# A change to a kernel

A Trainium2 kernel in raw Bass. Each change is traced through the code before it is run; then its result is given, and at the end why.

## The inputs

From the reference program:

~~~python
D_MODEL = 1024
BATCH = 1
SEQ = 2048
DEPTH = 1
HEAD_DIM = 64
N_HEADS_A = 8
N_HEADS_B = 8
WIDTH_A = N_HEADS_A * HEAD_DIM
WIDTH_B = N_HEADS_B * HEAD_DIM
MIX_WIDTH = WIDTH_A + WIDTH_B
IN_SIZES = (WIDTH_A, WIDTH_A, WIDTH_A, WIDTH_B, WIDTH_B, WIDTH_B, MIX_WIDTH)
IN_COLS = sum(IN_SIZES)
DILATED_CONFIGS = ((128, 1), (512, 4), (2048, 16))
BLK = 128
N_BUCKETS = 32
MAX_DISTANCE = 2048
LN_EPS = 1e-5
DEEPNORM_ALPHA = (2.0 * DEPTH) ** 0.25
DEEPNORM_BETA = (8.0 * DEPTH) ** -0.25
kernel_name = "hybrid_dilated_stickbreaking_deepnorm"
_drawn_inputs = setup_inputs
def setup_inputs(seed: int = 0) -> dict:
    key = jax.random.key(seed)
    ks = jax.random.split(key, 10)
    x = jax.random.normal(ks[0], (BATCH, SEQ, D_MODEL), jnp.float32)
    ln0_g = 1.0 + 0.02 * jax.random.normal(ks[1], (D_MODEL,), jnp.float32)
    ln0_b = 0.02 * jax.random.normal(ks[2], (D_MODEL,), jnp.float32)
    col_scale = np.ones((IN_COLS,), np.float32)
    offs = np.concatenate([[0], np.cumsum(IN_SIZES)])
    col_scale[offs[2]:offs[3]] = DEEPNORM_BETA
    col_scale[offs[5]:offs[6]] = DEEPNORM_BETA
    w_in = (jax.random.normal(ks[3], (DEPTH, D_MODEL, IN_COLS), jnp.float32)
            * (D_MODEL ** -0.5) * jnp.asarray(col_scale))
    w_out = (jax.random.normal(ks[4], (DEPTH, MIX_WIDTH, D_MODEL), jnp.float32)
             * (MIX_WIDTH ** -0.5) * DEEPNORM_BETA)
    b_out = 0.02 * jax.random.normal(ks[5], (DEPTH, D_MODEL), jnp.float32)
    ln_g = 1.0 + 0.02 * jax.random.normal(ks[6], (DEPTH, D_MODEL), jnp.float32)
    ln_b = 0.02 * jax.random.normal(ks[7], (DEPTH, D_MODEL), jnp.float32)
    rel_bias = 0.5 * jax.random.normal(ks[8], (N_BUCKETS, N_HEADS_A), jnp.float32)
    return {"x": x, "ln0_g": ln0_g, "ln0_b": ln0_b, "w_in": w_in, "w_out": w_out,
            "b_out": b_out, "ln_g": ln_g, "ln_b": ln_b, "rel_bias": rel_bias}
def setup_inputs(seed=0):
    import zlib
    import numpy as np
    out = dict(_drawn_inputs(seed))
    spreads = {}
    factors = {'ln0_b': 2.73, 'b_out': 3.228, 'ln_g': 2.74, 'ln_b': 2.868, 'rel_bias': 8.0}
    for name, (base, spread) in spreads.items():
        noise = np.random.default_rng([zlib.crc32(name.encode()), seed]).standard_normal(out[name].shape)
        drawn = base * np.exp(spread * noise) if base else spread * noise
        out[name] = __import__('jax').numpy.asarray(drawn.astype(out[name].dtype))
    for name, factor in factors.items():
        out[name] = (out[name] * factor).astype(out[name].dtype)
    return out
~~~

## The kernel

This version passes the check below. Parts that the changes do not touch are left out, as marked.

~~~python
from contextlib import ExitStack
import numpy as np
import concourse.bass as bass
from concourse import mybir
F32 = mybir.dt.float32
F32R = mybir.dt.float32r
ALU = mybir.AluOpType
ACT = mybir.ActivationFunctionType
T = 2048
D = 1024
DH = 64
HEADS = 8
# ... lines 13 to 16 left out
KD = D // P
TB = T // P
CH = 512
NCH = T // CH
# ... lines 21 to 62 left out
class Memory:
# ... lines 64 to 66 left out
    def sb(self, name, shape, dtype=F32):
        return self.stack.enter_context(self.nc.sbuf_tensor(name, shape, dtype))
    def ps(self, name, shape=(P, CH)):
        return self.stack.enter_context(self.nc.psum_tensor(name, list(shape), F32))
    def ring(self, name, n, shape, dtype=F32):
        return [self.sb(f"{name}{i}", shape, dtype) for i in range(n)]
    def banks(self, name, n):
        return [self.ps(f"{name}{i}") for i in range(n)]
    def sems(self, name, n):
        return [self.sem(f"{name}{i}") for i in range(n)]
    def sem(self, name):
        self.semaphores.append(self.stack.enter_context(self.nc.semaphore(name)))
        return self.semaphores[-1]
# ... lines 80 to 93 stand in the diff
    STEPS = 2 * KD
    ST_SLOTS, T_SLOTS, V_SLOTS = 3, 2, 2
    K_OF = list(range(KD)) + [k for j in range(HALF) for k in (j, HALF + j)]
    A11, A12, S4, S2, S1, S3, A22 = range(PRODUCTS)
    OPERAND = ((0, 0), (0, HALF), (1, HALF), (2, HALF), (2, 0), (3, 0), (3, HALF))
    BANK = (0, 1, 2, 3, 0, 1, 3)
    T2_, T1_, T3_, T4_ = range(4)
# ... lines 101 to 107 stand in the diff
        for i in range(PAIRS):
            a, b = FIRST_TILE[i], FIRST_TILE[i] + 1
            RESULTS += [(a, 2 * p), (a, 2 * p + 1), (b, 2 * p), (b, 2 * p + 1)]
    KIND = [TILES[t][0] for t, _ in RESULTS]
    PER_PASS = 2 * LEAD + 4 * PAIRS
    C11, C12, C21, C22 = range(4)
    WHOLE = {C11: SUM11, C12: SUM12, C21: SUM21, C22: SUM22}
    PAIR_KIND = [TILES[FIRST_TILE[i]][0] for i in range(PAIRS)]
# ... lines 116 to 126 left out
    for n, kind in enumerate(KIND):
        pair = (n % PER_PASS - 2 * LEAD) // 4
# ... lines 129 to 136 left out
    def result(p, i, c):
        return PER_PASS * p + 2 * LEAD + 4 * i + c
    def early(p, chunk, t):
        return PER_PASS * p + LEAD * chunk + t
    def led(p, s, t):
        return p * (STEPS * LEAD + PRODUCTS * PAIRS) + s * LEAD + t + 1
    def made(p, i, r):
        return p * (STEPS * LEAD + PRODUCTS * PAIRS) + STEPS * LEAD + PRODUCTS * i + r + 1
# ... lines 145 to 152 left out
        elif i in VALUE_PAIRS:
            turns = (i, 5), (i + 1, 2), (i + 1, 3), (i + 1, 4)
        else:
            turns = (i, 5 if i - 1 in VALUE_PAIRS else 4), (i, 6), (i + 1, 1), (i + 1, 2)
        for c, turn in enumerate(turns):
            TURN.setdefault(turn, []).append((i, c))
    def lead_split(p, t):
        return p * (LEAD + PRODUCTS * PAIRS) + t + 1
# ... lines 161 to 167 stand in the diff
            if p == 0:
                return 0
            p, e = p - 1, e + 2 * LEAD + PRODUCTS * PAIRS
        if e < 2 * LEAD:
            return led(p, STEPS - 1 if e % 2 else STEPS - 2, e // 2)
        i, r = divmod(e - 2 * LEAD, PRODUCTS)
        return made(p, i, r)
    with ExitStack() as stack:
        m = Memory(nc, stack)
        x_even = m.ring("x_sb", QB, [P, D])
        w_hi = m.sb("w_hi", [P, RING * HALF, P], F32R)
        w_lo = m.sb("w_lo", [P, RING * HALF, P], F32R)
# ... lines 180 to 208 left out
        lead_loaded, raw_loaded, s_done = m.sems("lead_loaded", LEAD), m.sems("raw_loaded", 2), m.sem("s_done")
        w_hi_done, w_split = m.sem("w_hi_done"), m.sem("w_split")
        used, p1_copied, sum_done = m.sem("used"), m.sem("p1_copied"), m.sem("front_sum_done")
# ... lines 212 to 217 left out
        H_PIECES, H_STEP = 16, HALF // 2
# ... lines 219 to 222 left out
        def w_block(p, e):
            s = slot_of(p, e) * HALF
            return slice(s, s + HALF)
        def f_tile(p, i, c):
            return F[{C11: 0, C21: 1 + i % 2, C12: 3, C22: 4}[c]]
        def source(n):
            p, rest = divmod(n, PER_PASS)
            if rest < 2 * LEAD:
                chunk, t = divmod(rest, LEAD)
                return (EVEN_BANKS, ODD_BANKS)[chunk][t][:], (used, led(p, KD * (chunk + 1) - 1, t))
            i, c = divmod(rest - 2 * LEAD, 4)
            return f_tile(p, i, c), (sum_done, summed(p, i, WHOLE[c]))
        def values_ready(n):
            p, rest = divmod(n, PER_PASS)
            i, c = divmod(rest - 2 * LEAD, 4)
            return sum_done, summed(p, i, WHOLE[c])
        def toe_row(c):
            return lead_raw[c // 2].rearrange("p k c -> p (k c)")[0:N_BUCKETS + 1, CH * (c % 2):CH * (c % 2) + TOE]
        def toe_result(c):
            return lead_raw[2 + c // 2].rearrange("p k c -> p (k c)")[0:HEADS, CH * (c % 2):CH * (c % 2) + TOE]
# ... lines 243 to 246 left out
        def store(sp, n):
            t, ch = RESULTS[n]
            kind, row, j = TILES[t]
            cols = slice(ch * CH, (ch + 1) * CH)
# ... lines 251 to 283 left out
        def _(sp):
            def load_x(n):
                sp.dma_start(x_tile(n)[:], x[n * P:(n + 1) * P, :]).then_inc(x_loaded[n % (2 * QB)], 16)
            def load_lead(t):
                sp.dma_start(lead_raw[t], w_tiles[t]).then_inc(lead_loaded[t], 16)
            def load_raw(i, t):
                sp.dma_start(raw[t], w_tiles[FIRST_TILE[i] + t]).then_inc(raw_loaded[t], 16)
# ... lines 291 to 296 left out
            for t in range(LEAD):
# ... lines 298 to 302 left out
            for p in range(PASSES):
# ... lines 304 to 310 left out
                for t in range(LEAD):
                    store(sp, early(p, 0, t))
                for i in range(PAIRS):
                    for r in range(PRODUCTS):
                        if i == 0 and r in (1, 2, 4, 6):
                            store(sp, early(p, 1, (1, 2, 4, 6).index(r)))
                        if i < 2 and r == 1:
                            sp.wait_ge(s_done, 4 * (PAIRS * p + i + 1))
                            sp.wait_ge(w_split, block_split(p, i, A12))
                            load_raw(i + 1, 0)
                        if r == (4 if i == 0 else 2) and i + 1 < PAIRS:
                            sp.wait_ge(w_split, block_split(p, i, A22))
                            load_raw(i + 1, 1)
                        if r == 6 and 0 < i and i + 2 < PAIRS:
                            sp.wait_ge(s_done, 4 * (PAIRS * p + i + 2))
                            sp.wait_ge(w_split, block_split(p, i + 1, A12))
                            load_raw(i + 2, 0)
                        for done, c in TURN.get((i, r - 1) if r else (i - 1, PRODUCTS - 1), ()):
                            store(sp, result(p, done, c))
                        if p == 0:
# ... lines 331 to 336 left out
                            if i == PAIRS - 2 and r == 3:
                                sp.wait_ge(toe_sent, 16 * 3)
                                for t in range(LEAD):
                                    load_lead(t)
                            if i == PAIRS - 1 and r == 0:
                                sp.wait_ge(s_done, 4 * PAIRS)
                                sp.wait_ge(w_split, block_split(0, PAIRS - 1, A12))
                                load_x(2 * QB)
                            if i == PAIRS - 1 and r == 2:
                                sp.wait_ge(w_split, block_split(0, PAIRS - 1, S3))
# ... lines 347 to 397 left out
        def _(pe):
# ... lines 399 to 423 left out
            def lead(p, s):
                chunk, k = s // KD, K_OF[s]
                pe.wait_ge(lo_done, STEPS * p + s + 1)
                for t in range(LEAD):
                    if s == 0:
                        pe.wait_ge(w_split, lead_split(p, t))
                    if s % KD == 0:
                        lead_bank(p, chunk, t)
                    wk = slot_of(p, 2 * t + k // HALF) * HALF + k % HALF
                    bank = (EVEN_BANKS, ODD_BANKS)[chunk][t]
                    pe.matmul(bank[:], w_hi[:, wk, :], h_hi[chunk][:, k, :], start=s % KD == 0, stop=False)
                    pe.matmul(bank[:], w_hi[:, wk, :], h_lo[chunk][:, k, :], start=False, stop=False)
                    pe.matmul(bank[:], w_lo[:, wk, :], h_hi[chunk][:, k, :], start=False, stop=s % KD == KD - 1) \
# ... lines 437 to 446 left out
            def product(p, i, r):
                pe.wait_ge(w_split, block_split(p, i, r))
                product_bank(p, i, r)
                h, first_k = OPERAND[r]
                bank, ws = acc[BANK[r]], slot_of(p, 2 * LEAD + PRODUCTS * i + r) * HALF
                for j in range(HALF):
                    if i == 0 and r in T_OF:
                        pe.wait_ge(t_lo_done, 4 * HALF * p + HALF * T_OF[r] + j + 1)
                    if p + 1 < PASSES and i == PAIRS - 1 and r == PRODUCTS - 1 and j >= HALF - T_SLOTS:
                        transposes(p + 1, j - (HALF - T_SLOTS))
                    pe.matmul(bank[:], w_hi[:, ws + j, :], h_hi[h][:, first_k + j, :],
                              start=j == 0, stop=False)
                    pe.matmul(bank[:], w_hi[:, ws + j, :], h_lo[h][:, first_k + j, :], start=False, stop=False)
                    last = pe.matmul(bank[:], w_lo[:, ws + j, :], h_hi[h][:, first_k + j, :], start=False, stop=j == HALF - 1)
                last.then_inc(used, 1)
            def transpose_values(n):
# ... lines 463 to 466 left out
                else:
                    p, rest = divmod(n, PER_PASS)
                    pe.wait_ge(*values_ready(n))
                    src = f_tile(p, *divmod(rest - 2 * LEAD, 4))
                if v >= V_SLOTS:
                    pe.wait_ge(second_done, V_RESULTS[v - V_SLOTS] + 1)
                if n == result(n // PER_PASS, VALUE_PAIRS[0], C11):
                    pe.wait_ge(second_done, early(n // PER_PASS, 1, LEAD - 1) + 1)
# ... lines 475 to 481 left out
            for p in range(PASSES):
# ... lines 483 to 489 left out
                for i in range(PAIRS):
                    for r in range(PRODUCTS):
# ... lines 492 to 504 left out
                            toeplitz(2)
        @block.scalar
        def _(act):
            with nc.allow_non_contiguous_dma("two short vectors"):
                act.dma_start(g_col[:], ln_g.rearrange("(k p) -> p k", p=P)).then_inc(col_loaded, 16)
                act.dma_start(b_col[:], ln_b.rearrange("(k p) -> p k", p=P)).then_inc(col_loaded, 16)
            def high_lead(p, t):
# ... lines 512 to 519 stand in the diff
                    src = raw[r == A22][:, 0:HALF, :] if r == A11 else raw[r == A22][:, HALF:KD, :]
                else:
                    act.wait_ge(s_done, 4 * (PAIRS * p + i) + SUM_ORDER.index(r) + 1)
                    src = sums[r].rearrange("p (k c) -> p k c", k=HALF)
                if p > 0 or i > 0 or r != A11:
                    act.wait_ge(used, emptied(p, 2 * LEAD + PRODUCTS * i + r))
                act.activation(w_hi[:, w_block(p, 2 * LEAD + PRODUCTS * i + r), :], src, ACT.Copy).then_inc(w_hi_done, 1)
            def produce(p, s):
# ... lines 528 to 532 left out
                if p > 0 and s == HALF:
                    act.wait_ge(used, made(p - 1, PAIRS - 1, PRODUCTS - 1))
# ... lines 535 to 538 left out
                act.activation(h_hi[chunk][:, k, :], whole, ACT.Copy).then_inc(hi_done, 1)
            def high_t(p, j, which):
# ... lines 541 to 545 left out
                act.activation(h_hi[tile][:, k + j, :], full[tile - 2][:, k + j, :], ACT.Copy).then_inc(t_hi_done, 1)
            def copy_p1(p, i):
# ... lines 548 to 550 left out
                act.activation(p1, acc[0][:], ACT.Copy).then_inc(p1_copied, 1)
            def first(n):
# ... lines 553 to 555 left out
                if kind in ("vb", "va"):
                    v = V_INDEX[n]
                    act.wait_ge(vtp_done, v + 1)
                    if kind == "va":
                        act.activation(st_hi(n)[:, 0:CH // 2], vtp[v % V_SLOTS][:, 0:CH // 2], ACT.Copy) \
# ... lines 561 to 564 left out
                    act.activation(dst[:, :, 0:DH], src, ACT.Copy).then_inc(first_done, 1)
# ... lines 566 to 569 left out
                if kind == "qk":
                    act.activation(hi.bitcast(F32R), src, ACT.Copy).then_inc(first_done, 1)
# ... lines 572 to 582 left out
            for p in range(PASSES):
                for s in range(STEPS):
                    c = s - KD
                    if c == 1:
                        first(early(p, 0, 0))
                        first(early(p, 0, 1))
                    if p == 0 or s > 1:
                        produce(p, s)
                    if p == 0 and s == 0:
                        for t in range(1, LEAD):
                            high_lead(0, t)
                    if p > 0 and s == 0:
                        first(result(p - 1, PAIRS - 1, C21))
                    if p > 0 and s == 1:
                        first(result(p - 1, PAIRS - 1, C22))
                    if c in (4, 6):
                        first(early(p, 0, c // 2))
# ... lines 600 to 605 left out
                for i in range(PAIRS):
                    for r in range(PRODUCTS):
                        if r == 1:
                            copy_p1(p, i)
                        if i == 0:
                            if r == 0:
# ... lines 612 to 614 left out
                                first(early(p, 1, 0))
                                high_t(p, HALF - 1, T1_)
                            if r == 1:
# ... lines 618 to 620 left out
                                first(early(p, 1, 1))
                            if r == 2:
                                high_block(p, 0, S1)
                            if r == 3:
                                high_block(p, 0, A22)
                                first(early(p, 1, 2))
                            if r == 4:
                                high_block(p, 0, S3)
                            if r == 5:
                                first(early(p, 1, 3))
# ... lines 631 to 651 left out
                        for done, c in TURN.get((i, r), ()):
                            first(result(p, done, c))
                        for c in TOE_TURN.get((i, r), ()) if p == 0 else ():
                            act.wait_ge(toe_mm, c + 1)
                            act.activation(toe_result(c), toe_ps[c][0:HEADS, 0:TOE], ACT.Copy,
# ... lines 657 to 660 left out
            first(result(PASSES - 1, PAIRS - 1, C21))
        @block.vector
        def _(dve):
# ... lines 664 to 667 left out
                    last = dve.bn_stats(stats[n % 2][:, 6 * half:6 * half + 6],
                                        x_tile(n)[:, half * CH:(half + 1) * CH])
                last.then_inc(stats_done, 1)
                dve.wait_ge(stats_done, n + 1)
                dve.bn_aggr(mv[:, n, :], stats[n % 2][:]).then_inc(mv_done, 1)
            def normalise(n):
                dve.wait_ge(rstd_done, n + 1)
                dve.tensor_scalar(x_tile(n)[:], x_tile(n)[:], mv[:, n, 0:1],
# ... lines 676 to 684 stand in the diff
                    src = raw[r == A22][:, 0:HALF, :] if r == A11 else raw[r == A22][:, HALF:KD, :]
                else:
                    src = sums[r].rearrange("p (k c) -> p k c", k=HALF)
                s = w_block(p, 2 * LEAD + PRODUCTS * i + r)
                dve.tensor_tensor(w_lo[:, s, :], src, w_hi[:, s, :].bitcast(F32), ALU.subtract).then_inc(w_split, 1)
            def low_h(p, s):
                chunk, k = s // KD, K_OF[s]
                dve.wait_ge(hi_done, STEPS * p + s + 1)
                whole = full[(k < HALF) == (chunk == 1)][:, k, :]
                dve.tensor_tensor(h_lo[chunk][:, k, :], whole, h_hi[chunk][:, k, :].bitcast(F32),
                                  ALU.subtract).then_inc(lo_done, 1)
            def t1(p, j):
                b11, b12 = full[0][:, j, :], full[1][:, j, :]
                dve.wait_ge(lo_done, STEPS * p + KD + 2 * j + 1)
                dve.tensor_tensor(b11, b12, b11, ALU.subtract).then_inc(t13_done, 1)
            def t3(p, j):
# ... lines 701 to 703 left out
                dve.tensor_tensor(b12, b22, b12, ALU.subtract).then_inc(t13_done, 1)
            def t2(p, j):
                b22, t1_ = full[0][:, HALF + j, :], full[0][:, j, :]
                dve.wait_ge(t13_done, 2 * (HALF * p + j) + 2)
                dve.tensor_tensor(b22, b22, t1_, ALU.subtract).then_inc(t24_done, 1)
            def t4(p, j):
                b21, t2_ = full[1][:, HALF + j, :], full[0][:, HALF + j, :]
                dve.wait_ge(t24_done, 2 * (HALF * p + j) + 1)
                dve.tensor_tensor(b21, b21, t2_, ALU.subtract).then_inc(t24_done, 1)
            def weigh(p, i, which):
# ... lines 714 to 716 left out
                if which == S3:
                    for t in range(2):
                        dve.wait_ge(raw_loaded[t], 16 * (PAIRS * p + i + 1))
                    if i > 0:
                        dve.wait_ge(w_split, block_split(p, i - 1, S3))
                    dve.tensor_tensor(sums[S3], a11, a21, ALU.subtract).then_inc(s_done, 1)
# ... lines 723 to 725 left out
                elif which == S2:
                    dve.wait_ge(s_done, n + 2)
                    dve.tensor_tensor(sums[S2], sums[S1], a11, ALU.subtract).then_inc(s_done, 1)
                else:
                    dve.wait_ge(s_done, n + 3)
                    dve.tensor_tensor(sums[S4], a12, sums[S2], ALU.subtract).then_inc(s_done, 1)
            def low_t(p, j, which):
# ... lines 733 to 736 left out
                dve.tensor_tensor(h_lo[tile][:, k + j, :], full[tile - 2][:, k + j, :],
                                  h_hi[tile][:, k + j, :].bitcast(F32), ALU.subtract).then_inc(t_lo_done, 1)
# ... lines 739 to 753 left out
            def differences(n):
                t, ch = RESULTS[n]
                p, rest = divmod(n, PER_PASS)
                f, j, u = f_tile(p, *divmod(rest - 2 * LEAD, 4)), TILES[t][2], V_VB.index(n)
# ... lines 758 to 762 left out
                else:
                    before = V_VB.index(RESULTS.index((t, ch - 1)))
                    dve.wait_ge(vend_done, before + 1)
                    dve.tensor_tensor(tin[u % 2][:, 0:1], vend[:, j, ch * QB - 1:ch * QB], f[:, 0:1], ALU.subtract)
                dve.tensor_copy(vend[:, j, ch * QB:(ch + 1) * QB], f[:, P - 1:CH:P]).then_inc(vend_done, 1)
                dve.tensor_tensor(tin[u % 2][:, 1:CH], f[:, 0:CH - 1], f[:, 1:CH], ALU.subtract).then_inc(tin_done, 1)
            def second(n):
                kind = KIND[n]
                dve.wait_ge(first_done, n + 1)
                if kind in ("vb", "va"):
# ... lines 773 to 779 left out
                    dve.tensor_tensor(dst[:, :, DH:2 * DH].bitcast(F32R), src, dst[:, :, 0:DH],
                                      ALU.subtract).then_inc(second_done, 1)
# ... lines 782 to 784 left out
                if kind == "qk":
                    last = dve.tensor_tensor(lo.bitcast(F32R), src, hi, ALU.subtract)
# ... lines 787 to 792 left out
            for p in range(PASSES):
                for s in range(STEPS):
                    c = s - KD
                    if c == 1:
                        second(early(p, 0, 0))
                        second(early(p, 0, 1))
                    if p == 0 or s > 1:
                        low_h(p, s)
                    if p == 0 and s == 0:
                        for t in range(1, LEAD):
                            low_lead(0, t)
                    if p > 0 and s == 0:
                        combine(p - 1, PAIRS - 1, SUM21)
                        second(result(p - 1, PAIRS - 1, C21))
                    if p > 0 and s == 1:
                        second(result(p - 1, PAIRS - 1, C22))
# ... lines 809 to 825 left out
                    if c in (4, 6):
                        second(early(p, 0, c // 2))
# ... lines 828 to 833 left out
                for i in range(PAIRS):
                    last_of_pass = p + 1 < PASSES and i == PAIRS - 1
                    for r in range(PRODUCTS):
# ... lines 837 to 848 left out
                        if i == 0:
                            if r == 0:
                                low_block(p, 0, A12)
                                low_block(p, 0, S4)
                                second(early(p, 1, 0))
                                t4(p, HALF - 1)
                                low_t(p, HALF - 1, T2_)
                            if r == 1:
                                low_block(p, 0, S2)
                                second(early(p, 1, 1))
# ... lines 859 to 864 left out
                            if r == 3:
                                low_block(p, 0, A22)
                                second(early(p, 1, 2))
# ... lines 868 to 873 left out
                            if r == 5:
# ... lines 875 to 877 left out
                                second(early(p, 1, 3))
# ... lines 879 to 908 left out
                        for done, c in TURN.get((i, r), ()):
                            second(result(p, done, c))
# ... lines 911 to 920 left out
            second(result(PASSES - 1, PAIRS - 1, C21))
        return FrontEnd(m.semaphores, close, settle, last_first, last_second, (w_split, PASSES * (LEAD + PRODUCTS * PAIRS)), used,
# ... lines 923 to 929 left out
        self.used, self.made = used, made
        self.sums, self.vend_stored, self.stores = sums, vend_stored, stores
class StickEnd:
    def __init__(self, close, stored, banks, results, values):
        self.close, self.stored = close, stored
        self.banks, self.results = banks, results
        self.values = values
class HeadTiles:
    QK_LOADS = 5
    FIRST_LOADS = NCH * QK_LOADS
# ... lines 940 to 942 left out
        last = h_last[:].rearrange("p k c -> p (k c)")
# ... lines 944 to 969 left out
    def load_qk(self, sp, qk_hi_d, qk_lo_d, head, par, loaded, cols=slice(0, T)):
# ... lines 971 to 981 left out
def stick_phase(nc, block, front, heads, a_stored, y_stored, h_hi, h_lo, w_tiles, h_d, qk_hi_d, qk_lo_d, gate_d, dv_d, vend_d,
                toe_d, mask, ident, y_d):
    QB_STEPS = NCH * (NCH + 1) // 2 * QB
    UNITS = [(h, g, c) for h in range(HEADS) for g in range(NCH) for c in range(g, -1, -1)]
    STEPS = len(UNITS) * QB
    GROUPS = HEADS * NCH
    LAST = [QB * n + QB - 1 for n, (h, g, c) in enumerate(UNITS) if c == 0]
    TRANSPOSE_LAG, HIGH_LAG, LOW_LAG, VALUES_LAG = 8, 8, 8, 11
    W_SLOTS, Z_SLOTS, T_SLOTS, PART_SLOTS, Q_SLOTS = 12, 2, 2, 4, 3
    Q_ROW, K_ROW = 2 * WIDTH, 3 * WIDTH
    CHUNKS = (2, 3, 0, 1)
    A_GROUPS = A_TILES * NCH
    A_STEPS = A_GROUPS * KD * 3
    FIRST = KD * 3
    H_PIECES = 4
# ... lines 997 to 1018 left out
    DEALT = deal()
    A_END = [next(s for s in range(STEPS) if DEALT[s] >= (a + 1) * KD * 3) for a in range(A_GROUPS)]
    FIRST_FREE = next(n for n in range(GROUPS) if LAST[n] > A_END[A_TILES * (NCH - 1) - 1])
    def a_group(a):
        kind, row, _ = TILES[W_TILES + a % A_TILES]
        return kind, row, CHUNKS[a // A_TILES]
# ... lines 1025 to 1027 left out
    with ExitStack() as stack:
        m = Memory(nc, stack)
        wa_hi1, wa_lo1 = m.sb("wa_hi1", [P, KD, P], F32R), m.sb("wa_lo1", [P, KD, P], F32R)
        W = m.ring("W", W_SLOTS, [P, CH])
# ... lines 1032 to 1045 left out
        k_both.append(m.sb("kb_both0", [P, T], F32R))
# ... lines 1047 to 1057 left out
        k_loaded = [m.sems(f"kb{par}_loaded", NCH) for par in range(2)]
        dv_loaded = [m.sems(f"dv{par}_loaded", NCH) for par in range(2)]
# ... lines 1060 to 1069 left out
        def store_y(sp, n):
            h, g = divmod(n, NCH)
# ... lines 1072 to 1074 left out
        def store_a(sp, a):
            kind, row, ch = a_group(a)
            cols = slice(ch * CH, (ch + 1) * CH)
# ... lines 1078 to 1088 left out
        def _(sp):
            def load_k(h, c):
                if h >= 2:
                    sp.wait_ge(z_done, QB_STEPS * (h - 1))
                cols = slice(c * CH, (c + 1) * CH)
# ... lines 1094 to 1098 left out
            def load_q(n):
                if n >= Q_SLOTS:
                    sp.wait_ge(z_done, LAST[n - Q_SLOTS] + 1)
                h, g = divmod(n, NCH)
                row, cols = Q_ROW + h * DH, slice(g * CH, (g + 1) * CH)
# ... lines 1104 to 1112 left out
            def load_gate(n):
                if n >= 2:
                    sp.wait_ge(y_done, n - 1)
                h, g = divmod(n, NCH)
                sp.dma_start(gate[n % 2][:], gate_d[WIDTH + h * DH:WIDTH + (h + 1) * DH, g * CH:(g + 1) * CH]) \
                    .then_inc(gate_loaded[n % 2], 16)
            def load_wa(a):
                if a >= 2:
                    sp.wait_ge(wa_split, a - 1)
                sp.dma_start(wa_raw[a % 2][:], w_tiles[W_TILES + a % A_TILES]).then_inc(wa_loaded[a % 2], 16)
            def load_h(ch, piece):
                sp.wait_ge(a_done, A_TILES * (ch - 1))
                part, piece = divmod(piece, H_PIECES)
                ks = slice(piece * KD // H_PIECES, (piece + 1) * KD // H_PIECES)
                tile = (h_hi, h_lo)[part][ch % 2]
# ... lines 1128 to 1134 stand in the diff
                    heads.load_qk(sp, qk_hi_d, qk_lo_d, 0, 0, heads.first_loaded, slice(ch * CH, (ch + 1) * CH))
            def load_first_bias():
                heads.load_bias(sp, toe_d, 0, 0)
            later = {}
            def plan(s, what, *args):
                later.setdefault(s, []).append((what, args))
            plan(2, load_dv, 0, 1)
            plan(6, load_k, 0, 3)
            plan(6, load_dv, 0, 2)
            plan(8, load_dv, 0, 3)
            for c in range(NCH):
                plan(10 + 6 * c, load_k, 1, c)
                plan(13 + 6 * c, load_dv, 1, c)
            for h in range(2, HEADS):
                for c in range(NCH):
                    plan(QB_STEPS * (h - 1) + 2 + c, load_k, h, c)
                    plan(QB_STEPS * (h - 1) + VALUES_LAG + 2 + c, load_dv, h, c)
            for n in range(GROUPS):
                if n + Q_SLOTS < GROUPS:
                    plan(LAST[n] + 1, load_q, n + Q_SLOTS)
                if n + 1 < GROUPS:
                    plan(LAST[n] + VALUES_LAG + 4, store_y, sp, n)
                if n + 2 < GROUPS:
                    plan(LAST[n] + VALUES_LAG + 4, load_gate, n + 2)
            for a in range(A_GROUPS):
                if a + 3 < A_GROUPS:
                    plan(A_END[a] + 1, load_wa, a + 3)
                if a + 1 < A_GROUPS:
                    plan(A_END[a] + 3, store_a, sp, a)
            for ch in (2, 3):
                for piece in range(2 * H_PIECES):
# ... lines 1166 to 1172 stand in the diff
            load_k(0, 1)
            sp.wait_ge(*front.weights_split)
            load_wa(0)
            load_wa(1)
            sp.wait_ge(front.used, front.made(PASSES - 1, last, 3))
            load_q(0)
            front.close(sp, 0)
            sp.wait_ge(*front.vend_stored)
# ... lines 1181 to 1200 left out
        def _(pool):
            def split_wa(a):
# ... lines 1203 to 1207 left out
                pool.tensor_tensor(wa_lo[a % 2][:], wa_raw[a % 2][:], wa_hi[a % 2][:].bitcast(F32),
                                   ALU.subtract).then_inc(wa_split, 1)
# ... lines 1210 to 1220 left out
            for n in range(GROUPS):
                if n >= 1:
                    pool.wait_ge(y_done, n)
                while split < A_GROUPS and A_END[split - 2] + 1 <= LAST[n] + VALUES_LAG + 3:
# ... lines 1225 to 1227 left out
                if n == FIRST_FREE:
                    pool.wait_ge(a_done, A_TILES * (NCH - 1))
# ... lines 1230 to 1239 left out
                h, g = divmod(n, NCH)
# ... lines 1241 to 1249 left out
        def _(pe):
            def scores(n):
                (h, g, c), i = UNITS[n // QB], n % QB
                group = h * NCH + g
# ... lines 1254 to 1259 left out
                q, k = slice(i * P, (i + 1) * P), slice(c * CH, c * CH + width)
# ... lines 1261 to 1274 left out
            def values(n):
                (h, g, c), j = UNITS[n // QB], n % QB
                group = h * NCH + g
# ... lines 1278 to 1282 left out
                cols = slice(first_block(n) * P, CH)
# ... lines 1284 to 1288 left out
            def project(steps):
                for step in steps:
                    a, rest = divmod(step, KD * 3)
                    k, part = divmod(rest, 3)
                    ch = a // A_TILES
                    if rest == 0:
                        pe.wait_ge(wa_split, a + 1)
                        if ch >= 2 and a % A_TILES == 0:
# ... lines 1297 to 1317 left out
        def _(act):
# ... lines 1319 to 1323 left out
            def high_part(n):
                cols = slice(first_block(n) * P, CH)
# ... lines 1326 to 1328 left out
                act.activation(WT_hi[n % PART_SLOTS][:, cols], t_ps[n % T_SLOTS][:, cols], ACT.Copy) \
                    .then_inc(hi_done, 1)
            def copy_low(group):
# ... lines 1332 to 1334 left out
                act.activation(o_low[group % 2][:], o_ps[group % 2][DH:P, :], ACT.Copy).then_inc(low_copied, 1)
            def first(a):
# ... lines 1337 to 1340 left out
                if a_group(a)[0] == "qk":
                    act.activation(hi.bitcast(F32R), acc[a % 2][:], ACT.Copy).then_inc(a_first, 1)
# ... lines 1343 to 1345 left out
            for s in range(STEPS + VALUES_LAG + 2):
# ... lines 1347 to 1352 left out
                for a in range(A_GROUPS):
                    if A_END[a] == s - 1:
                        first(a)
# ... lines 1356 to 1358 left out
        def _(dve):
            def scan(n):
# ... lines 1361 to 1365 left out
                if c == g:
                    first = 1.0
                    above = ones_above[:, CH - width:CH]
                else:
                    dve.wait_ge(scan_done, n - QB + 1)
                    first = W[(n - QB) % W_SLOTS][:, 0:1]
                    above = zeros[:, 0:width]
                dve.tensor_tensor_scan(W[n % W_SLOTS][:, 0:width][:, ::-1], z_ps[n % Z_SLOTS][:, 0:width][:, ::-1],
                                       above[:, ::-1], first, ALU.mult, ALU.max).then_inc(scan_done, 1)
            def low_part(n):
                cols = slice(first_block(n) * P, CH)
# ... lines 1377 to 1379 left out
                dve.tensor_tensor(WT_lo[n % PART_SLOTS][:, cols], t_ps[n % T_SLOTS][:, cols],
                                  WT_hi[n % PART_SLOTS][:, cols].bitcast(F32), ALU.subtract).then_inc(lo_done, 1)
# ... lines 1382 to 1387 left out
            def second(a):
                dve.wait_ge(a_first, a + 1)
                hi, lo = st[a % 2][:, 0:CH], st[a % 2][:, CH:2 * CH]
                if a_group(a)[0] == "qk":
                    dve.tensor_tensor(lo.bitcast(F32R), acc[a % 2][:], hi, ALU.subtract).then_inc(a_second, 1)
# ... lines 1393 to 1397 left out
            for s in range(STEPS + VALUES_LAG + 2):
# ... lines 1399 to 1407 left out
                for a in range(A_GROUPS):
                    if A_END[a] == s - 1:
                        second(a)
                if s - VALUES_LAG - 1 in LAST:
                    add_halves(LAST.index(s - VALUES_LAG - 1))
    stored = [(a_stored[slot], a_stored_by(A_GROUPS - 2 + slot)) for slot in range(2)]
    stored += [(y_stored[slot], 16 * GROUPS // 2) for slot in range(2)]
    return StickEnd(close, stored, [(scan_done, STEPS), (lo_done, STEPS), (a_second, A_GROUPS)], (sum_done, GROUPS),
                    (av_done, QB_STEPS * (HEADS - 1)))
def dilated_phase(nc, block, stick, heads, tail, w_out, qk_hi_d, qk_lo_d, gate_d, va_d, toe_d, ident, y_d):
    TURN_HEADS = 2
    PAIRS = HEADS // TURN_HEADS
# ... lines 1420 to 1449 left out
    with ExitStack() as stack:
# ... lines 1451 to 1492 left out
        def _(sp):
# ... lines 1494 to 1498 left out
            def finish(pair):
                for ch in range(NCH):
                    sp.wait_ge(gated, 2 + at(pair, NCH, ch + 1))
                    sp.dma_start(y_d[bass.ds(pair * P, P), ch * CH:(ch + 1) * CH],
                                 gate[:, ch * CH:(ch + 1) * CH]).then_inc(y_stored, 16)
                sp.wait_ge(y_stored, at(pair, 16 * NCH, 16 * NCH))
# ... lines 1505 to 1554 left out
            for semaphore, count in stick.stored:
# ... lines 1556 to 1568 left out
        def _(pe):
            pe.sem_inc(pt_done, SCORE_SLOTS)
            pe.sem_inc(pv_done, PART_SLOTS)
            pe.sem_inc(y_done, NCH)
# ... lines 1573 to 1577 left out
            def scores(it, b):
                par, bunch = b // NB, BUNCHES[b % NB][0]
                if b % NB == 0:
                    first = isinstance(it, int) and it == 0
                    if first:
                        pe.wait_ge(heads.zeros_set, par + 1)
                    if first and par == 0:
# ... lines 1585 to 1593 left out
                for c, idx, r, n, nk, col in bunch:
# ... lines 1595 to 1598 left out
                    q = slice(q0, q0 + d * (P - 1) + 1, d)
                    k = slice(k0, k0 + d * (nk * P - 1) + 1, d)
                    if c == 2 or c == 1 and not in_place:
                        q_hi, q_lo, q = heads.q_hi_res[c], heads.q_lo_res[c], slice(idx * P, (idx + 1) * P)
                    if c == 1 and not in_place:
                        keys, k = heads.k_res[c], slice((idx - nk + 1) * P, (idx + 1) * P)
# ... lines 1605 to 1633 left out
            def transpose_pair(pair):
                pe.wait_ge(merged, 1 + at(pair, 2, 2))
                for ch in range(NCH):
                    pe.wait_ge(gated, at(pair, NCH, ch + 1))
# ... lines 1638 to 1652 left out
        def _(act):
# ... lines 1654 to 1663 left out
            def take_out(it, par, bank, b):
# ... lines 1665 to 1667 left out
                act.activation(rows[par][:, c, PER_BANK * part:PER_BANK * (part + 1), 0:DH],
                               o_ps[n % 2][:].rearrange("p (i d) -> p i d", d=DH), ACT.Copy).then_inc(rows_done, 1)
# ... lines 1670 to 1685 left out
        def _(dve):
# ... lines 1687 to 1732 left out
            def apply_gate(pair, ch):
                if ch == 0:
                    dve.wait_ge(gate_loaded, at(pair, 16, 16))
                dve.wait_ge(y_done, NCH + at(pair, NCH, ch + 1))
# ... lines 1737 to 1753 left out
        def _(pool):
            def merge(it, par):
                h = at(it, 2, par)
                pool.wait_ge(weigh_done, h + 1)
                if par == 0:
                    pool.wait_ge(y_done, at(it, NCH, NCH))
# ... lines 1760 to 1783 left out
            for semaphore, count in stick.stored:
# ... lines 1785 to 1801 left out
class Tail:
    K_ORDER = (4, 5, 6, 7, 0, 1, 2, 3)
# ... lines 1804 to 1851 left out
def output_phase(nc, block, banks, tail, x, mv_all, rstd_all, y_d, w_out, ident, ln0_g, ln0_b, b_out, ln_g, ln_b, out):
    FIRST, AHEAD, RAW, K_ORDER, K_AHEAD = tail.FIRST, tail.AHEAD, tail.RAW, tail.K_ORDER, tail.K_AHEAD
# ... lines 1854 to 1856 left out
    MIDDLE = K_ORDER[K_AHEAD:-1]
# ... lines 1858 to 1862 left out
    with ExitStack() as stack:
# ... lines 1864 to 1905 left out
        stored = m.sems("out_stored", 2)
# ... lines 1907 to 1910 left out
        def y_of(part, n, k):
# ... lines 1912 to 1915 left out
            tile, first = ((mid_hi, mid_lo)[part], MIDDLE[0]) if k in MIDDLE else ((tail.y_hi, tail.y_lo)[part], K_ORDER[0])
            return tile[:, k - first, n * P:(n + 1) * P]
        @block.sync
        def _(sp):
            def load_y(n):
# ... lines 1921 to 1923 left out
                for first, end in ((0, LAST_K), (LAST_K + 1, KD)):
                    at_k = LOADED.index(first)
                    sp.dma_start(y_sb[slot][:, at_k:at_k + end - first, :],
                                 y_d[first * P:end * P, cols].rearrange("(k p) t -> p k t", p=P)).then_inc(y_loaded[slot], 16)
# ... lines 1928 to 1931 left out
            def store(n):
                sp.wait_ge(res_done, n + 1)
                sp.dma_start(out[n * P:(n + 1) * P, :], res[n % 2]).then_inc(stored[n % 2], 16)
            def store_last():
                n = TB - 1
                for half in range(HALVES):
                    cols = slice(half * CH, (half + 1) * CH)
                    sp.wait_ge(res_done, n + half + 1)
                    sp.dma_start(out[n * P:(n + 1) * P, cols], res[n % 2][:, cols]).then_inc(stored[n % 2], 16)
# ... lines 1941 to 1967 left out
            for n in (TB - 2, TB - 1):
                sp.wait_ge(stored[n % 2], 16 * (TB // 2 + n - (TB - 2)))
# ... lines 1970 to 2033 left out
        def _(act):
            def high_wo(i):
                act.wait_ge(tail.raw_loaded[i % RAW], 16 * (i // RAW + 1))
                act.activation(wo(0, i), tail.wo_raw[i % RAW], ACT.Copy).then_inc(wo_hi_done, 1)
            def high_last(ch):
                act.wait_ge(gated, ch + 1)
                cols = slice(ch * CH, (ch + 1) * CH)
                act.activation(y3_hi[:, cols], gate[:, cols], ACT.Copy).then_inc(y3_hi_done, 1)
            def high_y(n):
# ... lines 2043 to 2046 left out
                act.activation(y_hi[slot][:], y_sb[slot][:], ACT.Copy).then_inc(y_hi_done, 1)
# ... lines 2048 to 2053 left out
            act.activation(mid_hi, mid_raw[:], ACT.Copy).then_inc(mid_hi_done, 1)
# ... lines 2055 to 2059 left out
            for row in (g_res, b_res):
                act.activation(row[:], row[:], ACT.Copy, scale=ALPHA).then_inc(rows_scaled, 1)
# ... lines 2062 to 2066 left out
        def _(dve):
# ... lines 2068 to 2093 left out
            def split_wo(i):
                dve.wait_ge(wo_hi_done, i - AHEAD + 1)
                dve.tensor_tensor(wo(1, i), tail.wo_raw[i % RAW], wo(0, i).bitcast(F32), ALU.subtract).then_inc(wo_split, 1)
# ... lines 2097 to 2107 left out
            def split_y(n):
                slot = n % Y_SLOTS
                dve.wait_ge(y_hi_done, n - FIRST + 1)
                dve.tensor_tensor(y_lo[slot][:], y_sb[slot][:], y_hi[slot][:].bitcast(F32), ALU.subtract).then_inc(y_split, 1)
            def make_base(n):
                b = base[n % FIRST]
                dve.wait_ge(x_loaded[n % FIRST], 16 * (n // FIRST + 1))
                dve.scalar_tensor_tensor(b, b, mv_all[:, n, 0:1], g_res[:], ALU.subtract, ALU.mult).then_inc(base_step, 1)
# ... lines 2116 to 2138 left out
            def normalise(n):
# ... lines 2140 to 2143 left out
                if n >= 2:
                    dve.wait_ge(stored[n % 2], 16 * (n // 2))
                pieces = (slice(0, D),) if n + 1 < TB else (slice(0, CH), slice(CH, D))
                for i, cols in enumerate(pieces):
                    dve.scalar_tensor_tensor(r[:, cols], u[n % 2][:, cols], mv[n % 2][:, 0:1], g_row[:, cols],
                                             ALU.subtract, ALU.mult).then_inc(norm_step, 1)
# ... lines 2150 to 2157 left out
            dve.tensor_tensor(mid_lo, mid_raw[:], mid_hi.bitcast(F32), ALU.subtract).then_inc(mid_split, 1)
# ... lines 2159 to 2187 left out
def build(nc, x, ln0_g, ln0_b, w_tiles, w_out, b_out, ln_g, ln_b, rel_bias, onehot, mask, out):
# ... lines 2189 to 2199 left out
    with ExitStack() as stack:
# ... lines 2201 to 2203 left out
        stack.enter_context(nc.sbuf_tensor("gap_before_h", [P, 16], F32))
        toe_sent = Memory(nc, stack).sem("toe_sent")
        with ExitStack() as held:
            h_hi = [held.enter_context(nc.sbuf_tensor("h_hi0", [P, KD, CH], F32R))]
            h_lo = [held.enter_context(nc.sbuf_tensor("h_lo0", [P, KD, CH], F32R))]
            with nc.Block() as block:
                with ExitStack() as alias:
                    lead_raw = [alias.enter_context(nc.sbuf_tensor(f"lead_raw{t}", [P, KD, P], F32)) for t in range(2)]
                    alias.enter_context(nc.sbuf_tensor("over_h_hi1", [P, HALF, CH], F32))
                    lead_raw += [alias.enter_context(nc.sbuf_tensor(f"lead_raw{t}", [P, KD, P], F32)) for t in range(2, LEAD)]
# ... lines 2214 to 2238 left out
def kernel(x, ln0_g, ln0_b, w_in, w_out, b_out, ln_g, ln_b, rel_bias):
# ... lines 2240 to 2252 left out
    args = [nc.dram_tensor(name, a.shape, mybir.dt.from_np(a.dtype), kind="ExternalInput").ap()
# ... lines 2254 to 2258 left out
~~~

## The check

Each version is built for the chip and then run in the instruction-level simulator with its race detector on. The run must end, and the outputs must be finite and agree with the reference within bounds. A version can fail by a data race, a semaphore race, a deadlock, NaN or inf, wrong values, a read of memory that it has not written, or a refusal by the build. The simulator fills memory that was never written with NaN and refuses most reads of bytes that still belong to an earlier tile. The race detector takes semaphore waits and drains, with what follows from them, as order. Queue order serves between TensorE's matmuls and transposes, except in the row-tile case below; on another engine it does not order a compute instruction's write after an earlier compute instruction's read, whatever the distance. It also counts as data races, when nothing orders them, two engines on one PSUM bank and 32-partition quadrant, reads included; two matmuls from different row tiles of one tiling mode into one bank and quadrant; and two Pool instructions in which different Q7 cores both read or both write the same 16 partitions, the cores being counted from each operand's start partition. A wait on an engine's compute instruction covers its earlier compute instructions. Most reads of SBUF or PSUM bytes last written under another tensor's name are refused, padding included.

## Change 1, to the kernel above

~~~diff
--- before.py
+++ after.py
@@ -80,14 +80,16 @@
 SEGMENTS = (("qk", 3 * WIDTH, 2 * WIDTH, 8), ("vb", 5 * WIDTH, 0, 4), ("va", 2 * WIDTH, 0, 4),
             ("gate", GATE_COL + WIDTH, WIDTH, 4), ("qk", 0, 0, 8), ("gate", GATE_COL, 0, 4))
 TILES = [(kind, row + P * j, j) for kind, _, row, tiles in SEGMENTS for j in range(tiles)]
-W_TILES = 20
+W_TILES = 22
 A_TILES = len(TILES) - W_TILES
+FIRST_K = 24 - W_TILES
 HALF = KD // 2
 PASSES = 2
 LEAD = 4
 PAIRS = (W_TILES - LEAD) // 2
 PRODUCTS = 7
 RING = 9
+FIRST_SLOT = 4
 SUMS = 7
 def front_phase(nc, block, x, w_tiles, ln_g, ln_b, rel_bias, onehot, toe_d, qk_hi_d, qk_lo_d, gate_d, va_d, dv_d,
                 vend_d, h_d, toe_sent, ident, mv, rstd, h_hi, h_lo, full, lead_raw):
@@ -101,7 +103,7 @@
     SUM11, U2, U4, U3, SUM22, SUM12, SUM21 = range(SUMS)
     T_PLACE = ((2, HALF), (2, 0), (3, 0), (3, HALF))
     T_OF = {S2: T2_, S1: T1_, S3: T3_, A22: T4_}
-    FIRST_TILE = (4, 12, 8, 6, 14, 10, 16, 18)
+    FIRST_TILE = (4, 12, 8, 6, 14, 10, 20, 16, 18)
     RESULTS = []
     for p in range(PASSES):
         RESULTS += [(t, 2 * p) for t in range(LEAD)] + [(t, 2 * p + 1) for t in range(LEAD)]
@@ -161,7 +163,12 @@
     def block_split(p, i, r):
         return p * (LEAD + PRODUCTS * PAIRS) + LEAD + PRODUCTS * i + SPLIT_ORDER.index(r) + 1
     def slot_of(p, e):
-        return (p * (2 * LEAD + PRODUCTS * PAIRS) + e) % RING
+        return (p * (2 * LEAD + PRODUCTS * PAIRS) + e + FIRST_SLOT) % RING
+    def lead_pieces(p, t):
+        first, second = slot_of(p, 2 * t) * HALF, slot_of(p, 2 * t + 1) * HALF
+        if second == first + HALF:
+            return [(slice(first, first + KD), slice(0, KD))]
+        return [(slice(first, first + HALF), slice(0, HALF)), (slice(second, second + HALF), slice(HALF, KD))]
     def emptied(p, e):
         e -= RING
         if e < 0:
@@ -512,8 +519,9 @@
                 act.wait_ge(lead_loaded[t], 16 * (p + 1))
                 if p > 0:
                     act.wait_ge(used, emptied(p, 2 * t + 1))
-                s = slot_of(p, 2 * t) * HALF
-                act.activation(w_hi[:, s:s + KD, :], lead_raw[t], ACT.Copy).then_inc(w_hi_done, 1)
+                for slots, ks in lead_pieces(p, t):
+                    last = act.activation(w_hi[:, slots, :], lead_raw[t][:, ks, :], ACT.Copy)
+                last.then_inc(w_hi_done, 1)
             def high_block(p, i, r):
                 if r in (A11, A12, A22):
                     act.wait_ge(raw_loaded[r == A22], 16 * (PAIRS * p + i + 1))
@@ -676,9 +684,10 @@
                                   rstd[:, n:n + 1], ALU.subtract, ALU.mult).then_inc(xh_done, 1)
             def low_lead(p, t):
                 dve.wait_ge(w_hi_done, lead_split(p, t))
-                s = slot_of(p, 2 * t) * HALF
-                dve.tensor_tensor(w_lo[:, s:s + KD, :], lead_raw[t], w_hi[:, s:s + KD, :].bitcast(F32),
-                                  ALU.subtract).then_inc(w_split, 1)
+                for slots, ks in lead_pieces(p, t):
+                    last = dve.tensor_tensor(w_lo[:, slots, :], lead_raw[t][:, ks, :], w_hi[:, slots, :].bitcast(F32),
+                                             ALU.subtract)
+                last.then_inc(w_split, 1)
             def low_block(p, i, r):
                 dve.wait_ge(w_hi_done, block_split(p, i, r))
                 if r in (A11, A12, A22):
@@ -1128,7 +1137,7 @@
                 sp.dma_start(tile[:, ks, :].bitcast(F32), h_d[ch - 2, part, :, ks, :]).then_inc(h_loaded[ch % 2], 16)
             def load_first(upto):
                 chunks = CHUNKS[:NCH - 1] if upto < NCH else CHUNKS[NCH - 1:]
-                stored = A_TILES * (upto - 1) + 4
+                stored = A_TILES * (upto - 1) + FIRST_K
                 sp.wait_ge(a_done, A_TILES * (NCH - 1))
                 sp.wait_ge(a_stored[stored % 2], a_stored_by(stored))
                 for ch in chunks:
@@ -1166,7 +1175,7 @@
                     plan(A_END[A_TILES * (ch - 1) - 1] + 2 + 2 * piece, load_h, ch, piece)
             plan(A_END[A_TILES * (NCH - 1) - 1] + 6, load_first, NCH - 1)
             plan(A_END[A_TILES * (NCH - 1) - 1] + 8, load_first_bias)
-            plan(A_END[A_TILES * (NCH - 1) + 4] + 8, load_first, NCH)
+            plan(A_END[A_TILES * (NCH - 1) + FIRST_K] + 8, load_first, NCH)
             last = PAIRS - 1
             sp.wait_ge(front.used, front.made(PASSES - 1, last - 1, PRODUCTS - 1))
             load_k(0, 0)
~~~

### Trace

1. The diff, in order.
 - `W_TILES` 20 to 22, so `A_TILES` 12 to 10 and `PAIRS` 8 to 9. New `FIRST_K = 2`, `FIRST_SLOT = 4`.
 - `FIRST_TILE` gains a pair starting at tile 20, in position 6.
 - `slot_of` adds `FIRST_SLOT`. New `lead_pieces` gives one or two (slots, ks) ranges.
 - `high_lead` (ACT, `w_hi`, `w_hi_done`) and `low_lead` (DVE, `w_lo`, `w_split`) loop over the pieces, with one increment at the end.
 - `load_first` and its plan use `FIRST_K` instead of 4.

2. Tile coverage. `TILES` holds qk 0-7, vb 8-11, va 12-15, gate 16-19, qk 20-27, gate 28-31, 32 in all. The leads take 0-3. The pairs take 4-5, 12-13, 8-9, 6-7, 14-15, 10-11, 20-21, 16-17, 18-19. That is 4 to 21, each once, with nine entries for `PAIRS = 9`. `a_group` takes 22 to 31, ten tiles. Every tile is produced once. Pair 6 is two q tiles, rows 0 and 128, both of kind qk.

3. Slots in pass 0. A pass has 8 + 63 = 71 ring entries. Lead slots are (0+4)..(7+4) mod 9: tile 0 gets 4,5; tile 1 gets 6,7; tile 2 gets 8,0; tile 3 gets 1,2. Tile 2 wraps. `lead_pieces(0, 2)` has first = 32 and second = 0, so it returns slices 32:36 with ks 0:4 and 0:4 with ks 4:8. `w_hi` has 9*4 = 36 rows, so 32:36 stays inside. PE reads `slot_of(p, 2 * t + k // HALF) * HALF + k % HALF`: k = 3 gives 35, k = 4 gives 0. This agrees with the writes.

4. Slots in pass 1. The base is 71 + 4 = 75, 3 mod 9: leads are 3,4; 5,6; 7,8; 0,1. Nothing wraps, so each takes the single-piece branch, e.g. 28:36 for tile 2.

5. Does `emptied` still name the previous user of a slot? It subtracts 9, or carries `2 * LEAD + PRODUCTS * PAIRS` = 71 across the pass; the constant offset cancels. Pass 0 entry 8 (pair 0, A11) takes slot 12 mod 9 = 3, which no lead holds, so the skipped wait `if p > 0 or i > 0 or r != A11` is right. Entry 9 takes slot 4, last used by lead entry 0; `emptied` gives `led(0, STEPS-2, 0)`, the step where k = 3 of tile 0's first half is last used (`K_OF` in chunk 1 runs 0,4,1,5,2,6,3,7). For pass 1 lead 0, entry 1 gives entry 63 of pass 0: i = 7, r = 6, later than entry 62, so one wait covers both halves.

6. Does one increment for two instructions leave a piece uncovered? ACT's two copies write disjoint rows, and `last.then_inc(w_hi_done, 1)` sits on the second. A wait on it covers the earlier copy by the check's rule. DVE waits `w_hi_done, lead_split(p, t)` before both subtractions; PE waits `w_split` likewise. Counts remain one per lead, so `weights_split` = 2*(4+63) = 134 equals the real increments. The operands are SBUF slices [P,4,P] on dim 0 unchanged, and the two SBUF inputs both start at partition 0. `lead_raw[t]` already takes `.rearrange` in `toe_row`, then slices in the same helper, so slicing it is legal.

7. Raw loads. For i = 0 and 1 at r = 1, pairs 1 and 2 load; at r = 6 for i = 1..6, pairs 3..8. `raw[1]` loads i + 1 up to 8. All nine pairs are fetched, each with wait `16 * (PAIRS * p + i + 1)`: 16..144, then 160..288.

8. An odd `PAIRS` and `F[{... C21: 1 + i % 2 ...}]`. Formerly pair 7 used F[2] and the next pass's pair 0 used F[1]. Now pair 8 uses F[1] and pass 1's pair 0 uses F[1] too. Can the new write overtake the old reads? Result 42 (pair 8, C21) is read by `first` and `second` at s = 0 of pass 1; pair 0's sums come after all 16 lead steps. ACT's read is ordered by `dve.wait_ge(first_done, n + 1)`. DVE's own read is not ordered against its later write by queue alone. Three stage slots mean a later `first` in that slot must follow the store, which follows `second_done`; DVE then waits on `first_done` for that later result. With results 44 to 47 taken at c = 1, 4 and 6, such a chain exists before pair 0's sums, provided the slot waits in the unprinted lines of `store` and `first` are as the ring implies. The waits inside `combine` are also left out, so this step closes the place on the chain.

9. Turns for the new pair: i = 6 follows value pair 5, so (6,5), (6,6), (7,1), (7,2); pair 7 gets (7,4), (7,6), (8,1), (8,2). ACT, DVE and SP read the same `TURN` in the same order. The last pair gets (8,4), (8,6), (9,1), (9,2) by the same branch; SP's stores of its last results are left out.

10. Hand-over of the ring to the next phase. The last pair of pass 1 is entries 64..70: slots (71+64+4) mod 9 = 4 up to 145 mod 9 = 1. Before, (64+57) mod 9 = 4 up to 127 mod 9 = 1. `FIRST_SLOT = 4` keeps exactly the old final layout, so `load_k(0, 0)` after `made(1, last-1, 6)` meets the same free slots 2 and 3. An alias over the ring at the start, where the slot idle during the leads moved from 8 to 3, cannot be seen.

11. The projections in the second phase. `A_GROUPS` = 40, `A_STEPS` = 960 over 80*4 = 320 steps. `load_h(2, ...)` waits `a_done` 10 and `load_h(3, ...)` waits 20: the groups that use the replaced h tile. The `deal()` body is left out; `A_END` and `FIRST_FREE` are derived from it. The last two groups are 38 and 39, on stage slots 0 and 1, matching `A_GROUPS - 2 + slot`. Kinds are now six qk and four gate per chunk; the body of `a_stored_by` is unprinted.

12. Is the first head's data stored before `load_first`? Head 0 needs q tile 20 and k tile 24. Tile 24 is index 2 among the A tiles, hence `FIRST_K`. The waits become group 22 for three chunks and group 32 for the last, both on `a_stored[0]`. Group 32's store is planned at `A_END[32] + 3`, before the load at `+ 8`, so SP does not wait for its own later work. `a_done` 30 frees h tile 0 as before.

13. Tile 20 is now written by the front phase. Pass 1 pair 6 stores are n = 76..79, and later results are 80..87; the front returns `ALL_STORED` for each stage slot, so the stores of pair 6 are likely waited for before their rows are read, and SP's last front stores follow `second_done` of later results. The DRAM reads come far later. q values are copied unscaled in both paths (`ACT.Copy`), so the same rows receive the same quantity, only via the seven-product scheme that stick q already uses.

14. Weighing. No printed line shows a fault. The riskiest new access is the reuse of F[1] across the pass boundary, closed by `dve.wait_ge(first_done, n + 1)` with the stage ring. Next are the split lead writes to rows 32:36 and 0:4, closed by the single `last.then_inc` and PE's matching `wk`. The remaining risk lies in unprinted aliases and in waits that may assume an even `PAIRS`; if one failed, a data race would be met first. The forecast is a pass.

Verdict before the run: it passes the check (chance of passing: 77 in 100).

### Result

The version passed the check.

## Why change 1 passed

A near version failed with a data race:

~~~text
RaceCondition: Single-core race (core 0)
WRITE(kb_both0) without proper synchronization with prior op READ(w_hi) which is PE instruction #2097, but this WRITE is only synchronized with PE instructions through #2095. The current op is SDMA packets on HWDGE queue of SP (qSPDynamicHW) engines 0,1,2,3,4,5,6,7,8,9,10,11,12,13,14,15 (#237 on engine 0).
Prior Instruction I-3071 :  PE Matmult out=[dt.float32@proj2_set:[[512, 128], [1, 512]]] in=[dt.float32r@h_lo1_set+2048:[[4096, 128], [1, 512]], dt.float32r@w_hi_set+1024:[[4608, 128], [1, 128]]] start_tensor_calc=False stop_tensor_calc=False tile_size=(128, 128) tile_position=(0, 0) 
[cut]
~~~

From that version to this one:

~~~diff
--- before.py
+++ after.py
@@ -90,4 +90,5 @@
 PRODUCTS = 7
 RING = 9
+FIRST_SLOT = 4
 SUMS = 7
 def front_phase(nc, block, x, w_tiles, ln_g, ln_b, rel_bias, onehot, toe_d, qk_hi_d, qk_lo_d, gate_d, va_d, dv_d,
@@ -163,5 +164,5 @@
         return p * (LEAD + PRODUCTS * PAIRS) + LEAD + PRODUCTS * i + SPLIT_ORDER.index(r) + 1
     def slot_of(p, e):
-        return (p * (2 * LEAD + PRODUCTS * PAIRS) + e) % RING
+        return (p * (2 * LEAD + PRODUCTS * PAIRS) + e + FIRST_SLOT) % RING
     def lead_pieces(p, t):
         first, second = slot_of(p, 2 * t) * HALF, slot_of(p, 2 * t + 1) * HALF
~~~

The place that could most easily break is the ring hand-over to the next phase. A pass now has 8 + 63 = 71 ring entries, and the last pair of pass 1 takes entries 64 to 70. With `e + FIRST_SLOT`, (71 + 64 + 4) mod 9 = 4, so it fills slots 4 to 8, 0 and 1. In the kernel before the change, (64 + 57) mod 9 = 4 gave the same seven slots. Slots 2 and 3 are therefore idle when SP runs `load_k(0, 0)` and `load_k(0, 1)` after `front.made(PASSES - 1, last - 1, PRODUCTS - 1)`.

Without the offset the last pair fills slots 0 to 6. The message fits: `w_hi_set+1024` is row 8, the start of slot 2. `h_lo1_set+2048` is k = 4 of h tile 1, and `proj2_set` is bank 2. That is likely product S4 (r = 2), entry 66, at (71 + 66) mod 9 = 2. A DMA into `kb_both0` meets PE #2097 but is ordered only through #2095. Which load it is, and which wait gives #2095, the message does not say.

The rule comes from the message and the check: a DMA write over bytes that PE still reads needs a semaphore wait covering that read.

The trace in hindsight. The forecast was right. Step 10 decided it: it counted the last pair at slots 4 to 1, found the old layout unchanged and named slots 2 and 3 as the free ones for `load_k(0, 0)`. One clause of step 13 is false: stick q is tiles 0 to 3 (rows from `Q_ROW = 2 * WIDTH`), which the leads compute directly; the seven-product scheme already served stick k, tiles 4 to 7. The verdict does not rest on that clause. Step 14 ranked the reuse of F[1] and the split lead writes above this hand-over, though the near run fails at the hand-over. Step 8 rested on unprinted waits in `store` and `first`. Steps 9 to 11 left open SP's stores of the last pair's last results, an alias over slot 3 at the start, `deal()` and `a_stored_by`. The pass settles these for the checker; what they do on a chip is not run.

To carry over. When the number of entries through a ring changes, recount which slots the last users occupy, and compare them with the slots that the next phase's early loads overwrite under another tensor's name. A wait placed before the last users is enough only if those slots are idle.
